# A change to a kernel

A Trainium2 kernel in raw Bass for eight cores. Each change is traced through the code before it is run; then its result is given, and at the end why.

## The inputs

From the reference program:

~~~python
D_MODEL = 2048
BATCH = 8
SEQ = 2048
DEPTH = 1
N_META = 16
POOL_WIDTH = D_MODEL // 2
POOL_WINDOWS = (2, 4, 8, 16)
N_POOL_GROUPS = len(POOL_WINDOWS)
POOL_GROUP_DIM = POOL_WIDTH // N_POOL_GROUPS
CONV_WIDTH = D_MODEL // 2
CONV_KERNEL = 31
D_FF = 4 * D_MODEL
IN_COLS = POOL_WIDTH + 2 * CONV_WIDTH + 2 * D_MODEL
RMS_EPS = 1e-6
LN_EPS = 1e-5
def setup_inputs(seed: int = 0) -> dict:
    key = jax.random.key(seed)
    ks = jax.random.split(key, 24)
    f32 = jnp.float32
    n = lambda k, shape, s: jax.random.normal(k, shape, f32) * s
    gain = lambda k, shape: 1.0 + 0.05 * jax.random.normal(k, shape, f32)
    return {
        "x": jax.random.normal(ks[0], (BATCH, SEQ, D_MODEL), f32),
        "meta": n(ks[1], (N_META, D_MODEL), 1.0),
        "g_pre_mix": gain(ks[2], (DEPTH, D_MODEL)),
        "w_in": n(ks[3], (DEPTH, D_MODEL, IN_COLS), D_MODEL ** -0.5),
        "w_pool_grp": n(ks[4], (DEPTH, N_POOL_GROUPS, POOL_GROUP_DIM, POOL_GROUP_DIM), POOL_GROUP_DIM ** -0.5),
        "pool_scale": gain(ks[5], (DEPTH, POOL_WIDTH)),
        "w_pool_out": n(ks[6], (DEPTH, POOL_WIDTH, D_MODEL), POOL_WIDTH ** -0.5),
        "w_dw": n(ks[7], (DEPTH, CONV_KERNEL, CONV_WIDTH), CONV_KERNEL ** -0.5),
        "b_dw": n(ks[8], (DEPTH, CONV_WIDTH), 0.02),
        "conv_ln_g": gain(ks[9], (DEPTH, CONV_WIDTH)),
        "conv_ln_b": n(ks[10], (DEPTH, CONV_WIDTH), 0.02),
        "w_conv_out": n(ks[11], (DEPTH, CONV_WIDTH, D_MODEL), CONV_WIDTH ** -0.5),
        "w_o": n(ks[12], (DEPTH, D_MODEL, D_MODEL), D_MODEL ** -0.5),
        "g_post_mix": gain(ks[13], (DEPTH, D_MODEL)),
        "g_pre_mlp": gain(ks[14], (DEPTH, D_MODEL)),
        "w_up": n(ks[15], (DEPTH, D_MODEL, D_FF), D_MODEL ** -0.5),
        "w_down": n(ks[16], (DEPTH, D_FF, D_MODEL), D_FF ** -0.5),
        "g_post_mlp": gain(ks[17], (DEPTH, D_MODEL)),
    }
~~~

## The kernel

This version passes the check below. Parts that the changes do not touch are left out, as marked.

~~~python
import contextlib
import itertools
import numpy as np
import concourse.bass as bass
import concourse.mybir as mybir
from concourse.bass_utils import run_bass_kernel_spmd
F32 = mybir.dt.float32
BF16 = mybir.dt.bfloat16
F16 = mybir.dt.float16
AF = mybir.ActivationFunctionType
ALU = mybir.AluOpType
AX = mybir.AxisListType
# ... lines 13 to 17 left out
TP = 1024
NPASS = SEQ // TP
# ... lines 20 to 37 left out
    def at(self, sem, *step):
        if self.strict:
            return self.value[(sem,) + step]
        return self.value.get((sem,) + step, 1)
# ... lines 42 to 44 left out
    def wait_ge(self, sem, n):
        return self
# ... lines 47 to 50 left out
def build_program():
# ... lines 52 to 63 left out
    w_dn_d = din("w_dn", [32, 128, 4096])
# ... lines 65 to 72 left out
        return nc.alloc_sbuf_tensor_at(f"{name}_{cnt[0]}", list(shape), dt, offset=off).ap()
    ptr = [SB_BASE]
    def room(nbytes):
        at = ptr[0]
        ptr[0] += (nbytes + 31) // 32 * 32
        return at
    cst = sb(room(344 * 4), [128, 344], F32, "cst")
    wdw = cst[:, 0:248]
    gpm, gpl, gqm, gql = (cst[:, 248 + 16 * i:264 + 16 * i] for i in range(4))
    psc, bdw, lng, lnb = (cst[:, 312 + 8 * i:320 + 8 * i] for i in range(4))
    ones_f = sb(room(512), [128, 128], F32, "ones")
    eps = sb(room(12), [128, 3], F32, "eps")
    halo_z = sb(room(480), [128, 8, 15], F32, "haloz")
    halo_a = sb(room(480), [128, 8, 30], BF16, "haloa")
    wgrp = sb(room(4096), [128, 4, 2, 256], BF16, "wgrp")
    R0 = room(4 * 8192)
    U0 = room(32768)
    F0 = room(65536)
    H0 = room(32768)
    A0 = room(8 * 1056 * 2)
    P0 = room(16384)
    S0 = room(22528)
    SLOT_AT = [R0 + 8192 * i for i in range(4)] + [A0, A0 + 8192, P0, P0 + 8192]
    slots = [sb(SLOT_AT[i], [128, 4096], BF16, f"slot{i}") for i in range(8)]
    slots_up = [sb(SLOT_AT[i], [128, 16, 256], F16, f"slotup{i}") for i in range(4)]
    U = sb(U0, [128, 2, 16, 512], BF16, "u")
    raw = sb(A0, [128, 16, 512], BF16, "raw")
    un = sb(U0, [128, 2, 16, 512], F16, "un")
    sm1, sm2, sm4 = (sb(A0 + 8192 * i, [128, 8, 512], F16, f"sm{i}") for i in range(3))
    wsum = [sb(at, [128, 3, 8, 128], F16, "wsum") for at in (A0 + 24576, S0 + 4096)]
    F = sb(F0, [128, 2, 16, 512], F32, "f")
    zx = [sb(F0 + 4160 * i, [128, 1040], F32, f"zx{i}") for i in range(4)]
    gsa = [sb(F0 + 32768 * h, [128, 16, 512], BF16, f"gsa{h}") for h in range(2)]
    gsb = [sb(F0 + 32768 * h + 16384, [128, 16, 512], BF16, f"gsb{h}") for h in range(2)]
    hid = sb(H0, [128, 16, TP], BF16, "hid")
    cc = sb(H0, [128, 8, TP], F32, "cc")
    pB = [[sb(H0 + 4096 * j + 2048 * h, [128, 512], BF16, f"pB{j}_{h}") for j in range(8)] for h in range(2)]
    hsq = sb(H0, [128, 8, 512], F32, "hsq")
    vst = sb(H0 + 16384, [128, 2, TP], F32, "vst")
    sgst = sb(H0 + 24576, [128, 2, TP], F32, "sgst")
    aa = sb(A0, [128, 8, 1056], BF16, "aa")
    pA = sb(P0, [128, 8, TP], BF16, "pA")
    def piece(i, name):
        return sb(S0 + 2048 * i, [128, 512], F32, name)
    acs, acq = piece(0, "acs"), piece(1, "acq")
    csq = [piece(2 + i, f"csq{i}") for i in range(2)]
    sa = [[sb(U0 + 16384 * (1 - h) + 2048 * i, [128, 512], F32, f"sa{h}{i}") for i in range(8)] for h in range(2)]
    idle = piece(4, "idle")
    tb = [piece(6 + i, f"tb{i}") for i in range(2)]
    pt = [sb(S0 + 8192 + 4160 * i, [128, 1040], F32, f"pt{i}") for i in range(2)]
    accY, accH, r_o = piece(8, "accY"), piece(9, "accH"), piece(10, "ro")
    e4 = [piece(i, f"e4{i}") for i in range(2)]
    r_h = [piece(i, f"rh{i}") for i in range(2)]
    snap = [piece(i, f"snap{i}") for i in (5, 6, 7)] + [sb(A0 + 30720, [128, 512], F32, "snapx")] + [
        piece(i, f"snap{i}") for i in (0, 1)]
    hqs = [piece(2 + i, f"hqs{i}") for i in range(3)]
    NRS = 3
    rs = [piece(5 + i, f"rs{i}") for i in range(NRS)]
    x_r = [accY, accH]
    n_r = [r_o, piece(9, "rn1")]
    i_r = [r_o, piece(7, "ri1")]
    xsq0 = [accY, accH]
    metaT = sb(S0 + 2048, [128, 16, 16], F32, "metaT")
    msq = sb(S0 + 3072, [128, 16, 16], F32, "msq")
    vm = sb(S0, [128, 8, 16], F32, "vm")
    sgm = sb(S0 + 512, [128, 8, 16], F32, "sgm")
    uTm = sb(S0 + 1024, [128, 16, 16], BF16, "uTm")
    mss = sb(S0 + 1536, [128, 16], F32, "mss")
    mrt = sb(S0 + 1600, [128, 16], F32, "mrt")
    rowA = [cc[:, i, 0:512] for i in range(8)]
    rowB = [sb(H0 + 16384 + 2048 * i, [128, 512], F32, f"rowB{i}") for i in range(8)]
    rowX = [piece(2 + i, f"rowX{i}") for i in range(3)]
    rowV = [piece(2 + i, f"rowV{i}") for i in range(6)]
    rowU = sb(U0, [128, 16, 512], F32, "rowU")
    banks = [nc.alloc_psum_tensor(f"pb{i}", [128, 512], F32).ap() for i in range(8)]
    GATES = [(kind, t) for t in range(8) for kind in ("ga", "gb") if (kind, t) not in (("gb", 1), ("gb", 2))]
    FRONT = [("v", 0), ("g", 0), ("z", 0), ("z", 1), ("gb", 1), ("gb", 2), ("v", 1), ("g", 1), ("z", 2), ("z", 3), ("v", 2),
             ("g", 2), ("v", 3), ("g", 3)] + GATES
    FULL, LATE = (0, 1, 2, 3, 4, 5), (6, 7)
    IN_AT = {"z": 0, "v": 4, "g": 8, "ga": 12, "gb": 20}
# ... lines 153 to 159 stand in the diff
    def add_tile(name, src, slot):
        i = len(tiles)
        tile_to.append(slots_up[slot].rearrange("p k c -> p (k c)") if name[0] == "up" and name[2] > 0 else slots[slot])
        tile_no[name] = i
        tiles.append(src)
        slot_of.append(slot)
        slot_before.append(users[slot][-1] if users[slot] else None)
        users[slot].append(i)
        slot_use.append(len(users[slot]))
    after_conv, after_pool, after_sums = {}, {}, {}
    HALVED = [w_po_d[i] for i in range(4)] + [w_co_d[i] for i in range(4)] + [w_o_d[i] for i in range(8)]
    for s in range(NPASS):
        ahead = [((kind, s, t), w_in_d[IN_AT[kind] + t]) for kind, t in FRONT]
        for h in range(2):
            for og in range(4):
                ahead += [(("po", s, h, og), w_half_d[og]), (("co", s, h, og), w_half_d[4 + og])]
            if h == 0:
                ahead += [(("wo", s, 0, t), w_half_d[8 + t]) for t in range(8)]
        ring = itertools.cycle(range(4))
        for i, (name, src) in enumerate(ahead):
            add_tile(name, src, i + 2 if s == 0 and i in (4, 5) else next(ring))
        for t in range(8):
            add_tile(("wo", s, 1, t), w_half_d[8 + t], t)
        for q in range(4):
            for t in range(8):
                add_tile(("up", s, q, t), w_up_d[q * 8 + t], t if q == 0 else t % 4)
            for t in range(8):
# ... lines 187 to 193 stand in the diff
            after_pool[tile_no["wo", s, 1, t]] = s
    def cols(s, h):
        return slice(s * TP + h * 512, s * TP + h * 512 + 512)
    def groups(s):
        if s + 1 < NPASS:
            return [(0, 0, 512), (1, 0, 512)]
        return [(0, 0, 512), (1, 0, 256), (1, 256, 256)]
    LAST = NPASS - 1
    T = Counts()
    BK = {}
    with contextlib.ExitStack() as es:
        def semaphore(name):
            return es.enter_context(nc.semaphore("s_" + name))
        mm_done, act_done, dve_done = semaphore("mm_done"), semaphore("act_done"), semaphore("dve_done")
        tile_in = [semaphore(f"tile{i}") for i in range(8)]
        x0_in = [semaphore(f"x0_{i}") for i in range(8)]
        x1_in = [semaphore(f"x1_{i}") for i in range(4)]
        rowA_in = [semaphore(f"rowA{i}") for i in range(8)]
        rowB_in = [semaphore(f"rowB{i}") for i in range(8)]
        rowX_in = [semaphore(f"rowX{i}") for i in range(3)]
        rowV_in = [semaphore(f"rowV{i}") for i in range(6)]
        rowU_in = [semaphore(f"rowU{i}") for i in range(4)]
        h_kept = [semaphore(f"h_kept{i}") for i in range(2)]
        out_kept = [semaphore(f"out_kept{i}") for i in range(2)]
        halved = semaphore("halved")
        cst_in, meta_in, wgrp_in = (semaphore(n) for n in ("cst_in", "meta_in", "wgrp_in"))
        block = es.enter_context(nc.Block())
        def bank_of(*step):
            return banks[BK.get(step, 0)]
        def rowX_no(s, h, k):
            return (s - 1) * 32 + h * 16 + k
        def rowV_no(kind, s, h, k):
            return ((s - 1) * 64 if kind == "U" else s * 64 + 32) + h * 16 + k
        def tensor(e):
            ring = [0]
            freed = [None] * 8
            def take(i, step, by):
                if freed[i] is not None:
                    who, st = freed[i]
                    e.wait_ge(act_done if who == "act" else dve_done, T.at(who, *st))
                freed[i] = (by, step)
                BK[step] = i
                return banks[i]
            def next_bank(step, by):
                i = ring[0] % 6
                ring[0] += 1
                return take(i, step, by)
            def arrive(name):
                i = tile_no[name]
                e.wait_ge(tile_in[slot_of[i]], 16 * slot_use[i])
                return slots[slot_of[i]]
            def leave(name):
                T.value[("mm", "tile", tile_no[name])] = T.now["mm"]
            def group(step, by, w, n, c0, nk, rhs, pace=None, cols_n=512):
                bk = next_bank(step, by)
                for k in range(nk):
                    if pace is not None:
                        pace(k)
                    inst = e.matmul(bk[:, 0:cols_n], lhsT=w[:, k * n + c0:k * n + c0 + 128], rhs=rhs(k), start=(k == 0),
                                    stop=(k == nk - 1))
                inst.then_inc(mm_done, T.up("mm", *step))
            def raw_tile(kind, h, w):
                steps = [(kind, 0, oc, h) for oc in range(2)]
                bks = [next_bank(step, "act" if h == 1 and kind != "z" else "dve") for step in steps]
                for k in range(16):
                    if kind == "v" and h == 1:
                        e.wait_ge(dve_done, T.at("dve", "ux", h, k))
                    elif kind == "v":
                        e.wait_ge(act_done, T.at("act", "ux", h, k))
                    for oc in range(2):
                        inst = e.matmul(bks[oc], lhsT=w[:, k * 256 + oc * 128:k * 256 + oc * 128 + 128], rhs=raw[:, k, :],
                                        start=(k == 0), stop=(k == 15))
                        if k == 15:
                            inst.then_inc(mm_done, T.up("mm", *steps[oc]))
            def meta_group(kind, j, w, c0, i):
                step = ("m" + kind, j)
                bk = take(6 + i, step, "act")
                for k in range(16):
                    inst = e.matmul(bk[:, 0:16], lhsT=w[:, k * 256 + c0:k * 256 + c0 + 128], rhs=uTm[:, k, :],
                                    start=(k == 0), stop=(k == 15))
                inst.then_inc(mm_done, T.up("mm", *step))
            def ones_sum(step, acc, by, bk=6, n=512, c0=0):
                b = take(bk, step, by)
                e.matmul(b[:, c0:c0 + n], lhsT=ones_f, rhs=acc, start=True, stop=True).then_inc(
                    mm_done, T.up("mm", *step))
# ... lines 279 to 284 left out
            def in_tile(kind, s, t, w, halves):
                for h in halves:
                    for oc in range(2):
                        group((kind, s, 2 * t + oc, h), "act", w, 256, oc * 128, 16, lambda k: U[:, h, k, :], u_pace(s, h))
            def in_tile_pairs(kind, s, t, w, n_gate):
                for oc in range(2):
                    for h in range(2):
                        group((kind, s, 2 * t + oc, h), "act", w, 256, oc * 128, 16, lambda k: U[:, h, k, :], u_pace(s, h))
# ... lines 293 to 298 left out
            for s in range(NPASS):
# ... lines 300 to 327 left out
                def group_maps():
                    if s == 0:
                        e.wait_ge(wgrp_in, 16)
                    for g in range(4):
                        e.wait_ge(dve_done, T.at("dve", "dsb", s, 2 * g + 1))
                        for h in range(2):
                            for dj in range(2):
# ... lines 335 to 339 left out
                                inst.then_inc(mm_done, T.up("mm", "grp", s, 2 * g + dj, h))
# ... lines 341 to 372 left out
                def out_tile(h, t):
                    w = arrive(("wo", s, h, t))
                    for oc in range(2):
# ... lines 376 to 378 left out
                        group(("y", s, h, 2 * t + oc), "dve", w, 256, oc * 128, 16, lambda k: U[:, h, k, :], pace)
                    leave(("wo", s, h, t))
                def branches(h):
                    for pr in range(8 + AHEAD):
# ... lines 383 to 387 left out
                        if pr >= AHEAD - 1 and pr - AHEAD + 1 < 8:
                            convolved(h, pr - AHEAD + 1)
# ... lines 390 to 397 left out
                def up_tile(q, t, halves):
                    w = arrive(("up", s, q, t))
                    for oc in range(2):
                        for h in halves:
# ... lines 402 to 404 left out
                            group(("up", s, q, 2 * t + oc, h), "act", w, 256, oc * 128, 16, lambda k: U[:, h, k, :], pace)
# ... lines 406 to 410 left out
                def dn_first(q, steps, w):
                    at = [next_bank(step, "dve") for step, oc, h in steps]
                    for k0, k1 in ((0, 14), (14, 16)):
                        for bk, (step, oc, h) in zip(at, steps):
                            for k in range(k0, k1):
                                e.wait_ge(act_done, T.at("act", "hid", s, q, k, h))
                                inst = e.matmul(bk, lhsT=w[:, k * 256 + oc * 128:k * 256 + oc * 128 + 128],
                                                rhs=hid[:, k, h * 512:(h + 1) * 512], start=(k == 0), stop=(k == 15))
                            if k1 == 16:
                                inst.then_inc(mm_done, T.up("mm", *step))
                def dn_tile(q, t):
                    w = arrive(("dn", s, q, t))
                    if t == 0 and q > 0:
                        dn_first(q, [(("dn", s, q, oc, h), oc, h) for oc in range(2) for h in range(2)], w)
                    else:
                        for oc in range(2):
                            for h in range(2):
                                pace = None
                                if t == 0 and oc == 0:
                                    pace = lambda k: e.wait_ge(dve_done, T.at("dve", "hid", s, q, k, h))
                                group(("dn", s, q, 2 * t + oc, h), "dve", w, 256, oc * 128, 16,
                                      lambda k: hid[:, k, h * 512:(h + 1) * 512], pace)
# ... lines 433 to 436 left out
                    leave(("dn", s, q, t))
                def product(step, by, rhs, w):
# ... lines 439 to 441 left out
                    inst.then_inc(mm_done, T.up("mm", *step))
                def seven(q):
                    for t in range(8):
# ... lines 445 to 456 left out
                        product(("p5", s, q, t), "dve", lambda k: sm1[:, k, :], lambda k: ws[:, 0, k, :])
                        product(("p3", s, q, t), "dve", lambda k: sm4[:, k, :], lambda k: w[:, 8 + k, 128:256])
# ... lines 459 to 475 left out
                for g, (h, c0, n) in enumerate(groups(s)):
                    for t in range(8):
                        w = arrive(("dn", s, 3, t))
                        if t == 0 and g == 0:
                            dn_first(3, [(("dn3", s, g, oc), oc, 0) for oc in range(2)], w)
                        else:
                            for oc in range(2):
                                pace = None
                                if t == 0 and oc == 0 and c0 == 0:
                                    pace = lambda k: e.wait_ge(act_done, T.at("act", "hid", s, 3, k, h))
                                group(("dn3", s, g, 2 * t + oc), "dve", w, 256, oc * 128, 16,
                                      lambda k: hid[:, k, h * 512 + c0:h * 512 + c0 + n], pace, n)
                        leave(("dn", s, 3, t))
# ... lines 489 to 492 left out
            last = len(groups(LAST)) - 1
            h, c0, n = groups(LAST)[last]
            e.wait_ge(dve_done, T.at("dve", "af", LAST, last, 15))
            ones_sum(("NF", LAST, last), (accY, accH)[h][:, c0:c0 + n], "act", 6, n)
        def scalar(e):
            def root(step, dst, n=512, bias=eps[:, 0:1]):
                e.wait_ge(mm_done, T.at("mm", *step))
# ... lines 500 to 525 left out
            def in_evict(kind, s, j, h):
                e.wait_ge(mm_done, T.at("mm", kind, s, j, h))
# ... lines 528 to 558 left out
            def meta_evict(kind, j):
                e.wait_ge(mm_done, T.at("mm", "m" + kind, j))
# ... lines 561 to 589 left out
            for s in range(NPASS):
# ... lines 591 to 595 left out
                def group_evict():
                    for g in range(4):
                        for h in range(2):
                            e.wait_ge(mm_done, T.at("mm", "grp", s, 2 * g + 1, h))
# ... lines 600 to 604 left out
                def raw_copy(kind, held):
                    for j in range(2):
                        e.wait_ge(mm_done, T.at("mm", kind, 0, j, 1))
# ... lines 608 to 676 left out
                def y_evict(h, oc):
                    e.wait_ge(mm_done, T.at("mm", "y", s, h, oc))
# ... lines 679 to 683 left out
                def mlp_in(h, k):
# ... lines 685 to 687 left out
                    e.activation(out=U[:, h, k, :], in_=F[:, h, k, :], func=AF.Copy, scale=gpl[:, k:k + 1]).then_inc(
                        act_done, T.up("act", "u2", s, h, k))
                def h_square(h, k, n):
                    if k == 0:
                        if h == 0:
                            e.wait_ge(mm_done, T.at("mm", "NO", s, 1))
# ... lines 694 to 697 left out
                def relu(q, jj, h, n):
                    e.wait_ge(mm_done, T.at("mm", "up", s, q, jj, h))
# ... lines 700 to 743 left out
                e.wait_ge(dve_done, T.at("dve", "dn", s, 0, 15, 1))
                def relu_square(q, t, oc, h, n):
# ... lines 746 to 750 left out
                    e.activation(out=hid[:, j, h * 512:(h + 1) * 512], in_=snap[n % 6], func=AF.Square).then_inc(
                        act_done, T.up("act", "hid", s, q, j, h))
                    T.value[("act", "snap", s, n)] = T.now["act"]
                for q in range(1, 4):
                    for t in range(8):
                        n = ((q - 1) * 8 + t) * 4
                        e.wait_ge(mm_done, T.at("mm", "p1", s, q, t))
# ... lines 758 to 777 left out
                for g, (h, c0, w) in enumerate(groups(s)):
                    for oc in range(16):
# ... lines 780 to 783 left out
                        if s == LAST:
# ... lines 785 to 789 left out
            last = len(groups(LAST)) - 1
            h, c0, w = groups(LAST)[last]
            root(("NF", LAST, last), e4[h][:, c0:c0 + w], w)
        def vector(e):
# ... lines 794 to 804 left out
            def raw_u(k):
                e.wait_ge(x1_in[k // 4], 16)
                if k == 0:
                    e.wait_ge(mm_done, T.at("mm", "v", 0, 1, 0))
# ... lines 809 to 816 left out
            def scaled(h, k):
                e.scalar_tensor_tensor(out=U[:, h, k, :], in0=F[:, h, k, :], scalar=gpm[:, k:k + 1], in1=i_r[h],
                                       op0=ALU.mult, op1=ALU.mult).then_inc(dve_done, T.up("dve", "u", 0, h, k))
            def raw_evict(kind, h):
                half = slice(h * 512, (h + 1) * 512)
                for j in range(2):
                    e.wait_ge(mm_done, T.at("mm", kind, 0, j, h))
# ... lines 824 to 867 left out
            def tail(s, h, k):
# ... lines 869 to 871 left out
                if k > 0:
                    n = rowV_no("H", s, h, k - 1)
                    e.wait_ge(rowV_in[n % 6], 16 * (n // 6 + 1))
                    e.wait_ge(dve_done, T.at("dve", "fr", s, h, k - 1))
                    add(F[:, h, k - 1, :], F[:, h, k - 1, :], rowV[n % 6], "fin", s, h, k - 1)
            def last_tail(g, i):
                h, c0, w = groups(LAST)[g]
                part = F[:, h, 4 * i:4 * i + 4, c0:c0 + w]
                e.wait_ge(act_done, T.at("act", "fg", LAST, g, 4 * i + 3))
                e.tensor_tensor(out=part, in0=part, in1=e4[h][:, c0:c0 + w].unsqueeze(1).broadcast_to([128, 4, w]),
                                op=ALU.mult).then_inc(dve_done, T.up("dve", "fr", LAST, g, i))
                if c0 == 0:
                    e.wait_ge(rowU_in[i], 16 * (h + 1))
                e.wait_ge(dve_done, T.at("dve", "fr", LAST, g, i))
                add(part, part, rowU[:, 4 * i:4 * i + 4, c0:c0 + w], "fin", LAST, g, i)
            for s in range(NPASS):
# ... lines 888 to 891 left out
                def glu(j):
# ... lines 893 to 897 left out
                    if s == 0 and j == 0:
                        e.wait_ge(mm_done, T.at("mm", "z", 0, 1, 1))
# ... lines 900 to 935 left out
                def pool(j):
                    z = zx[j % 4]
                    if s == 0 and j == 0:
                        e.wait_ge(mm_done, T.at("mm", "tile", tile_no["gb", 0, 2]))
# ... lines 940 to 968 left out
                def ln_stats(h):
                    e.wait_ge(mm_done, T.at("mm", "lnq", s, h))
# ... lines 971 to 987 left out
                def gate_a(h, pr):
                    ring = sa[h]
                    for j in (2 * pr, 2 * pr + 1):
                        e.wait_ge(mm_done, T.at("mm", "ya", s, h, j))
# ... lines 992 to 995 left out
                def gate_b(h, pr):
                    ring = sa[h]
                    for j in (2 * pr, 2 * pr + 1):
                        e.wait_ge(mm_done, T.at("mm", "yb", s, h, j))
# ... lines 1000 to 1003 left out
                    for j in (2 * pr, 2 * pr + 1):
                        e.wait_ge(dve_done, T.at("dve", "yb", s, h, j))
                        add(U[:, h, j, :], tb[j % 2], ring[j % len(ring)], "m", s, h, j)
# ... lines 1007 to 1031 left out
                def square_hid(q, jj, h, n):
                    e.wait_ge(act_done, T.at("act", "up", s, q, jj, h))
                    e.tensor_tensor(out=hid[:, jj, h * 512:(h + 1) * 512], in0=rs[n % NRS], in1=rs[n % NRS],
                                    op=ALU.mult).then_inc(dve_done, T.up("dve", "hid", s, q, jj, h))
# ... lines 1036 to 1079 left out
                for pr in range(AHEAD):
                    gate_a(0, pr)
                for pr in range(8):
                    gate_b(0, pr)
                    if pr + AHEAD < 8:
                        gate_a(0, pr + AHEAD)
# ... lines 1086 to 1107 left out
                for pr in range(AHEAD):
                    gate_a(1, pr)
                inverse(r_o, "NO", s, 0)
                for pr in range(8):
                    gate_b(1, pr)
                    if pr + AHEAD < 8:
                        gate_a(1, pr + AHEAD)
# ... lines 1115 to 1144 left out
                def unit(h, k):
                    if h == 0 and k == 0:
                        e.wait_ge(mm_done, T.at("mm", "up", s, 0, 15, 1))
# ... lines 1148 to 1161 left out
                def w_sum(q, t, i):
                    w, to = slots_up[t % 4], wsum[t % 2]
                    b11, b12, b21, b22 = w[:, 0:8, 0:128], w[:, 0:8, 128:256], w[:, 8:16, 0:128], w[:, 8:16, 128:256]
                    if i == 0:
                        n = tile_no["up", s, q, t]
                        e.wait_ge(tile_in[slot_of[n]], 16 * slot_use[n])
                        if t >= 2:
                            e.wait_ge(mm_done, T.at("mm", "p4", s, q, t - 2))
                        elif q > 1:
                            e.wait_ge(mm_done, T.at("mm", "p4", s, q - 1, t + 6))
# ... lines 1172 to 1176 left out
                def plus(to, a, read, q, t, *step):
                    e.wait_ge(mm_done, T.at("mm", read, s, q, t))
                    add(to, bank_of(read, s, q, t), a, *step)
                def combine(q, t, ahead):
# ... lines 1181 to 1198 left out
                    plus(low, low, "p5", q, t, "low", s, q, t)
                    if n >= 4:
                        e.wait_ge(act_done, T.at("act", "snap", s, n - 3))
                    plus(c22, high, "p5", q, t, "up", s, q, 2 * t + 1, 1)
                    T.value[("dve", "p5", s, q, t)] = T.now.get("dve", 1)
                    if ahead:
                        w_sum(q, t + 1, 3)
                    e.wait_ge(dve_done, T.at("dve", "low", s, q, t))
                    plus(low, low, "p3", q, t, "up", s, q, 2 * t + 1, 0)
                    T.value[("dve", "p3", s, q, t)] = T.now.get("dve", 1)
                    e.wait_ge(dve_done, T.at("dve", "up", s, q, 2 * t + 1, 1))
                    plus(high, high, "p4", q, t, "up", s, q, 2 * t, 1)
                    T.value[("dve", "p4", s, q, t)] = T.now.get("dve", 1)
                for oc in range(16):
                    for k in (2 * oc, 2 * oc + 1):
                        if k < 16:
                            unit(0, k)
                            unit(1, k)
                    for h in range(2):
                        if oc == 0:
                            e.wait_ge(h_kept[h], 16 * (s + 1))
                            e.wait_ge(dve_done, T.at("dve", "r2", s, h))
                        e.wait_ge(mm_done, T.at("mm", "dn", s, 0, oc, h))
                        e.wait_ge(dve_done, T.at("dve", "un", s, h, oc))
                        e.tensor_tensor(out=F[:, h, oc, :], in0=bank_of("dn", s, 0, oc, h), in1=r_2[h],
                                        op=ALU.mult).then_inc(dve_done, T.up("dve", "dn", s, 0, oc, h))
                    if oc == 13:
                        for i in range(4):
                            w_sum(1, 0, i)
                    if oc >= 8:
                        tok_sums(oc - 8)
                for q in range(1, 4):
                    for t in range(8):
                        if q == 1 and t == 0:
                            e.wait_ge(dve_done, T.at("dve", "sm4", s, 7))
                        combine(q, t, t < 7)
                        if q == 2 and t == 1 and s + 1 < NPASS:
                            inverse(n_r[0], "N1", s + 1, 0)
                            inverse(n_r[1], "N1", s + 1, 1)
                    if q < 3:
                        for oc in range(16):
                            if oc == 14:
                                for i in range(4):
                                    w_sum(q + 1, 0, i)
                            for h in range(2):
                                e.wait_ge(mm_done, T.at("mm", "dn", s, q, oc, h))
                                add(F[:, h, oc, :], bank_of("dn", s, q, oc, h), F[:, h, oc, :], "dn", s, q, oc, h)
                                if q == 1 and s + 1 < NPASS:
                                    i = oc * 2 + h
                                    hh, k = i // 16, i % 16
                                    acc = x_r[hh]
                                    e.wait_ge(act_done, T.at("act", "q1", s + 1, hh, k))
                                    if k == 0:
                                        e.tensor_copy(out=acc, in_=banks[7]).then_inc(
                                            dve_done, T.up("dve", "a1", s + 1, hh, 0))
                                    else:
                                        add(acc, banks[7], acc, "a1", s + 1, hh, k)
                def f_sum(g, oc):
                    h, c0, w = groups(s)[g]
                    acc = (accY, accH)[h][:, c0:c0 + w]
                    e.wait_ge(act_done, T.at("act", "fq", s, g, oc))
                    if oc > 0:
                        e.wait_ge(dve_done, T.at("dve", "af", s, g, oc - 1))
                    if oc == 0:
                        e.tensor_copy(out=acc, in_=bank_of("dn3", s, g, oc)[:, 0:w]).then_inc(
                            dve_done, T.up("dve", "af", s, g, oc))
                    else:
                        add(acc, bank_of("dn3", s, g, oc)[:, 0:w], acc, "af", s, g, oc)
                    T.value[("dve", "dn3", s, g, oc)] = T.now.get("dve", 1)
                def next_u(i):
                    h, k = i // 16, i % 16
                    r = rowV_no("U", s + 1, h, k)
                    e.wait_ge(rowV_in[r % 6], 16 * (r // 6 + 1))
                    e.scalar_tensor_tensor(out=U[:, h, k, :], in0=rowV[r % 6], scalar=gpm[:, k:k + 1],
                                           in1=n_r[h], op0=ALU.mult, op1=ALU.mult).then_inc(
                        dve_done, T.up("dve", "u", s + 1, h, k))
                for g, (h, c0, w) in enumerate(groups(s)):
                    for oc in range(17):
                        if oc < 16:
                            part = F[:, h, oc, c0:c0 + w]
                            e.wait_ge(mm_done, T.at("mm", "dn3", s, g, oc))
# ... lines 1280 to 1288 stand in the diff
                        if g > 0 and s < LAST and oc >= 3:
                            tail(s, 0, oc - 3)
                        if g > 0 and s == LAST and oc in (4, 7, 10, 13):
                            last_tail(g - 1, (oc - 4) // 3)
                if s < LAST:
                    for k in range(14, 17):
                        tail(s, 0, k)
            last = len(groups(LAST)) - 1
            h, c0, w = groups(LAST)[last]
            inverse(e4[h][:, c0:c0 + w], "NF", LAST, last)
            for i in range(4):
                last_tail(last, i)
        def gpsimd(e):
            for i, src in enumerate(tiles):
                if i == 0:
                    e.wait_ge(x0_in[4], 16)
                if i == 5:
                    e.dma_start(out=wgrp.rearrange("p a b c -> p (a b c)"), in_=w_grp_d).then_inc(wgrp_in, 16)
                if i == tile_no["po", 0, 0, 0]:
                    e.wait_ge(halved, 16 * len(HALVED))
                if slot_before[i] is not None:
                    e.wait_ge(mm_done, T.at("mm", "tile", slot_before[i]))
                if i in after_conv:
                    for j in (4, 5, 6, 7):
                        e.wait_ge(dve_done, T.at("dve", "tap", after_conv[i], j, 1, KCONV - 1))
# ... lines 1314 to 1320 stand in the diff
        def sync(e):
            e.dma_start(out=cst, in_=cst_d).then_inc(cst_in, 16)
            for g in range(8):
                e.dma_start(out=F[:, 0, 2 * g:2 * g + 2, :],
                            in_=x_d[2 * g:2 * g + 2].rearrange("k p t -> p k t")[:, :, cols(0, 0)]).then_inc(x0_in[g], 16)
            e.dma_start(out=metaT.rearrange("p k t -> p (k t)"), in_=meta_d).then_inc(meta_in, 16)
            e.wait_ge(tile_in[6], 16)
            for g in range(4):
                e.dma_start(out=F[:, 1, 4 * g:4 * g + 4, :],
                            in_=x_d[4 * g:4 * g + 4].rearrange("k p t -> p k t")[:, :, cols(0, 1)]).then_inc(x1_in[g], 16)
            def keep_out(s, h, g):
                e.wait_ge(dve_done, T.at("dve", "fin", s, h, 4 * g + 3))
                e.dma_start(out=out_d[4 * g:4 * g + 4].rearrange("k p t -> p k t")[:, :, cols(s, h)],
                            in_=F[:, h, 4 * g:4 * g + 4, :]).then_inc(out_kept[h], 16)
            def row_x(s, h, k):
                n = rowX_no(s, h, k)
                if n >= 3:
                    e.wait_ge(act_done, T.at("act", "q1", s, (n - 3) % 32 // 16, (n - 3) % 16))
                e.dma_start(out=rowX[n % 3], in_=x_d[k][:, cols(s, h)]).then_inc(rowX_in[n % 3], 16)
            def row_v(kind, s, h, k):
                n = rowV_no(kind, s, h, k)
                if n >= 6:
                    p, at = (n - 6) // 64, (n - 6) % 64
                    if at < 32:
                        e.wait_ge(dve_done, T.at("dve", "u", p + 1, at // 16, at % 16))
                    else:
                        e.wait_ge(dve_done, T.at("dve", "fin", p, at % 32 // 16, at % 16))
                src = x_d if kind == "U" else h_d
                e.dma_start(out=rowV[n % 6], in_=src[k][:, cols(s, h)]).then_inc(rowV_in[n % 6], 16)
            for s in range(NPASS):
                e.wait_ge(mm_done, T.at("mm", "yb", s, 0, 15))
                for k in range(16):
                    if k >= 8:
                        e.wait_ge(dve_done, T.at("dve", "h", s, 0, k - 8))
                    e.dma_start(out=rowA[k % 8], in_=x_d[k][:, cols(s, 0)]).then_inc(rowA_in[k % 8], 16)
                e.wait_ge(mm_done, T.at("mm", "yb", s, 1, 15))
                for k in range(16):
                    if k < 8:
                        e.wait_ge(dve_done, T.at("dve", "h", s, 0, 12 + k // 2))
                    else:
                        e.wait_ge(dve_done, T.at("dve", "h", s, 1, k - 8))
                    e.dma_start(out=rowB[k % 8], in_=x_d[k][:, cols(s, 1)]).then_inc(rowB_in[k % 8], 16)
                e.dma_start(out=h_d.rearrange("k p t -> p k t")[:, :, cols(s, 0)], in_=F[:, 0, :, :]).then_inc(
                    h_kept[0], 16)
                e.wait_ge(dve_done, T.at("dve", "h", s, 1, 15))
                e.dma_start(out=h_d.rearrange("k p t -> p k t")[:, :, cols(s, 1)], in_=F[:, 1, :, :]).then_inc(
                    h_kept[1], 16)
                if s < LAST:
                    e.wait_ge(mm_done, T.at("mm", "p4", s, 1, 7))
                    for h in range(2):
                        for k in range(16):
                            row_x(s + 1, h, k)
                    e.wait_ge(act_done, T.at("act", "hid", s, 3, 14, 1))
                    for h in range(2):
                        for k in range(16):
                            row_v("U", s + 1, h, k)
                    for h in range(2):
                        for k in range(16):
                            row_v("H", s, h, k)
                            if k % 4 == 3 and k > 3:
                                keep_out(s, h, k // 4 - 1)
                        keep_out(s, h, 3)
            e.wait_ge(mm_done, T.at("mm", "p4", LAST, 3, 7))
            def last_rows(h, i):
                e.dma_start(out=rowU[:, 4 * i:4 * i + 4, :],
                            in_=h_d[4 * i:4 * i + 4].rearrange("k p t -> p k t")[:, :, cols(LAST, h)]).then_inc(
                    rowU_in[i], 16)
            for i in range(4):
                last_rows(0, i)
            for g, (h, c0, w) in enumerate(groups(LAST)):
                for i in range(4):
                    e.wait_ge(dve_done, T.at("dve", "fin", LAST, g, i))
                    at = LAST * TP + h * 512 + c0
                    e.dma_start(out=out_d[4 * i:4 * i + 4].rearrange("k p t -> p k t")[:, :, at:at + w],
                                in_=F[:, h, 4 * i:4 * i + 4, c0:c0 + w]).then_inc(out_kept[h], 16)
                    if h == 0:
                        last_rows(1, i)
            e.wait_ge(out_kept[0], 64 * NPASS)
            e.wait_ge(out_kept[1], 64 * NPASS + 64)
        for _ in range(2):
# ... lines 1401 to 1448 left out
~~~

## The check

Each version is built for the chip and then run in the instruction-level simulator with its race detector on. The run must end, and the outputs must be finite and agree with the reference within bounds. A version can fail by a data race, a semaphore race, a deadlock, NaN or inf, wrong values, a read of memory that it has not written, or a refusal by the build. The simulator fills memory that was never written with NaN and refuses most reads of bytes that still belong to an earlier tile.

## Change 1, to the kernel above

~~~diff
--- before.py
+++ after.py
@@ -153,7 +153,7 @@
     RAW, NEXT = FRONT[:3], FRONT[3:6]
     SUMS_AT, ROOT_AT = (15, 2), (15, 3)
     SQUARES_AT = {(3, 3): (0, 1), (8, 3): (2, 3), (12, 0): (4, 5), (15, 0): (6, 7)}
-    AHEAD = 3
+    AHEAD, LAG = 3, 4
     tiles, tile_no, slot_of, slot_use, slot_before = [], {}, [], [], []
     users = [[] for _ in range(8)]
     tile_to = []
@@ -187,7 +187,7 @@
                 add_tile(("dn", s, q, t), w_dn_d[q * 8 + t], t if q == 3 else t % 4)
             if q == 3:
                 for t in range(4, 8):
-                    after_sums[tile_no["dn", s, 3, t]] = s
+                    after_sums[tile_no["dn", s, 3, t]] = s, t
         for t in (4, 5):
             after_conv[tile_no["wo", s, 1, t]] = s
         for t in (6, 7):
@@ -1280,9 +1280,9 @@
                             add(part, bank_of("dn3", s, g, oc)[:, 0:w], part, "dn3", s, g, oc, "sum")
                         if oc > 0:
                             f_sum(g, oc - 1)
-                        if g == 0 and s < LAST and oc < 16:
-                            next_u(2 * oc)
-                            next_u(2 * oc + 1)
+                        if g == 0 and s < LAST and oc >= LAG:
+                            for i in range(3 * (oc - LAG), min(32, 3 * (oc - LAG) + 3)):
+                                next_u(i)
                         if g > 0 and oc == 2:
                             h0, d0, w0 = groups(s)[g - 1]
                             inverse(e4[h0][:, d0:d0 + w0], "NF", s, g - 1)
@@ -1314,7 +1314,13 @@
                 if i in after_pool:
                     e.wait_ge(mm_done, T.at("mm", "ya", after_pool[i], 1, 15))
                 if i in after_sums:
-                    e.wait_ge(act_done, T.at("act", "hid", after_sums[i], 3, 14, 1))
+                    s, t = after_sums[i]
+                    e.wait_ge(mm_done, T.at("mm", "p3" if t == 6 else "p5", s, 3, 7))
+                    if t == 7:
+                        e.wait_ge(act_done, T.at("act", "hid", s, 3, 14, 0))
+                    if t == 5 and s < LAST:
+                        for r in range(rowV_no("U", s + 1, 0, 0), rowV_no("U", s + 1, 0, 6)):
+                            e.wait_ge(rowV_in[r % 6], 16 * (r // 6 + 1))
                 e.dma_start(out=tile_to[i], in_=src).then_inc(tile_in[slot_of[i]], 16)
                 if 8 <= i < 8 + len(HALVED):
                     e.dma_start(out=w_half_d[i - 8], in_=HALVED[i - 8]).then_inc(halved, 16)
~~~

### Trace

1. Hunks in diff order.
   - `AHEAD, LAG = 3, 4`: a new constant.
   - `after_sums[...] = s, t`: a pair for the dn q=3 tiles in slots 4 to 7.
   - `next_u`: three rows per `oc` from `oc = 4`, instead of two from 0. It touches U, `rowV`, `n_r` and the "u" counts.
   - `gpsimd`: the wait on act "hid",3,14,1 becomes mm p5 or p3 of (3,7). Tile 7 adds act "hid",3,14,0, and tile 5 in pass 0 adds waits on `rowV_in[0..5]`.

2. Names. `LAG` and `AHEAD` are locals of `build_program`. `after_sums` is read only in `gpsimd`, where the pair is unpacked into `s, t`; the loop variables `i` and `src` are not overwritten. The keys ("mm","p5",s,3,7) and ("mm","p3",s,3,7) are registered by `product(("p5", s, q, t), ...)` and `product(("p3", ...))`. The key ("act","hid",s,3,14,0) comes from `relu_square`. All exist.

3. Row coverage in `next_u`. At oc=4 the range is 0..2, at oc=5 it is 3..5, at oc=9 it is 15..17, and at oc=13 it is 27..29. At oc=14 it is `range(30, min(32, 33))`, so 30 and 31. At oc=15 and 16 the ranges start at 33 and 36 with end 32 and are empty. All 32 rows occur once, in the same order, before g=1. The "u" counts are renumbered by `T.up`, and waiters use the names.

4. Does the later `next_u` meet an overwritten scale? `n_r[1]` is piece 9, the same bytes as `accH`. `f_sum` writes `accH` only for h=1, first at g=1, oc=1. Rows 16..31 read `n_r[1]` at g=0, oc 9 to 14, and `f_sum(0, ...)` writes `accY`, piece 8. `n_r[0]` is `r_o`, piece 10, and no printed line in g=0 writes it. `inverse` for "NF" comes in g=1. The scales survive.

5. Is U free at row 0? U and `un` share U0. By oc=4 the Vector queue has waited for mm "dn3",0,4, which the tensor queue issues after all products. The skill page on the TensorE says matmuls end in program order, so every read of `un` has ended. The move is later than before, so this is looser in time.

6. Can the lag block PSUM recycling? The dn3 groups use a ring of six banks, freed by ("dve","dn3"). The Vector queue at oc=4 waits for rows 0, 1, 2 of `rowV`. `sync` issues rows 0..5 after act "hid",3,14,1 with no further wait. Row 6 waits for "u",1,0,0, issued at oc=4; row 15 waits for "u",1,0,9, issued at oc=7, while row 15 itself is needed at oc=9. Row 31 needs "u" of row 25, made at oc=12. Within one oc, such as oc=6 with rows 6..8, the waits point at rows 0..2. None points forward. Row H number 32 waits for row 26, also made. No cycle.

7. Tile 5 in pass 0. `rowV_no("U", 1, 0, 0)` is 0 and `rowV_no("U", 1, 0, 6)` is 6, so the waits are `rowV_in[0..5] >= 16`. Could this close a loop? Tile 5 feeds oc=10 and 11. Rows 0..5 need `sync` to pass the `row_x` loop, whose waits are on act "q1" of the q=1 stage, and act "hid",3,14,1. The latter needs the products of q=3, whose weights are up tiles queued earlier on GpSimd. None needs tile 5. In pass 1 `s < LAST` is false. No loop.

8. Semaphore race on `rowV_in[0]`? The second increment comes from row 6, issued after "u",1,0,0, and that operation first waited for `rowV_in[0] >= 16`. Two DMAs on this semaphore are therefore never in flight together, so 16 means that row 0 has landed. The skill page on DMA warns of the shared in-flight case, and that case is absent. A late GpSimd wait sees a larger value, which still implies row 0.

9. Bytes of slots 4 to 7. A0 has 8·1056·2 = 16896 bytes, so P0 = A0+16896 and S0 = A0+33280. Slot 4 is A0+0..8192, exactly `sm1`. Slot 5 is 8192..16384, `sm2`. Slot 6 is 16896..25088: `sm4` (16384..24576) and the first 512 bytes of `wsum[0]` (24576..30720). Slot 7 is 25088..33280: the rest of `wsum[0]` and `snapx` (30720..32768).

10. `sm1` is read by p5, and slot 4 waits for p5(3,7). `sm4` is read by p3, and slot 6 waits for p3(3,7). `sm2` is read by a product in the left-out lines 445 to 456, which precede p5 in program order; completion in order then covers slot 5, unless a product after p3 reads it, which no printed line shows.

11. `wsum[0]` serves even t, so its last use is t=6. `w_sum` guards its reuse by p4 of t-2, which marks p4 as the last reader. p4(3,6) precedes p5(3,7) if `seven` issues each t in turn, as its loop and `combine` suggest. The last t=7 uses `wsum[1]` at S0+4096..10240, outside all four slots. A p4(3,7) still running therefore touches no slot bytes through `wsum`, and `un` lies at U0.

12. `snapx` is `snap[3]`. For q=3, t=7, n = (16+7)·4 = 92, giving indices 92..95, modulo 6: 2, 3, 4, 5. Only 93 uses `snapx`. Is 93 the one that "hid",3,14,0 reads? The four outputs are (14,0), `low` for (15,0), `high` for (14,1) and `c22` for (15,1). The wait `"snap", s, n - 3` before `c22` fits index n+3 = 95. The scalar queue waits for p1 right at the beginning of each t, which fits a copy of p1 into `snap[n]` that becomes `low`; then (14,0) is n+1 = 93. The index lines, 758 to 777 and 1181 to 1198, are left out. If 93 were `low` or `high`, slot 7 could overwrite it before the read. The printed lines favour the matching index but do not settle it.

13. Do the earlier waits also hold? Each tile still waits for mm "tile" of `slot_before`, and queue order puts tiles 4..7 behind tile 3, whose slot was held by up(3,7). S0 pieces are outside the slots. `row_v` keeps its wait on "hid",3,14,1, so `wsum[1]` and the `snap` pieces there stay protected.

14. Weighing: the row schedule is complete, no wait cycle appears, and slots 4 and 6 match their last readers exactly. The riskiest new access is the DMA into slot 7 over `snapx`, closed by the wait on act "hid",3,14,0 if index 93 is that output. The residual risk is a data race there or on `sm2`. A pass is the forecast.

Verdict before the run: it passes the check (chance of passing: 82 in 100).

### Result

The version passed the check. It also gave the right result on a Trainium2 chip.

## Why change 1 passed

A near version read memory that it had not written, or went out of bounds:

~~~text
RuntimeError: Attempt to read data for sbuf tensor sm2_24_66 (id: 29) accessed memory that's potentially conflicting with
  - slot6_13_55 (line 73, 
~~~

From that version to this one:

~~~diff
--- before.py
+++ after.py
@@ -182,16 +182,11 @@
             add_tile(("wo", s, 1, t), w_half_d[8 + t], t)
         for q in range(4):
-            if q == 3:
-                for t in (4, 5):
-                    add_tile(("dn", s, 3, t), w_dn_d[24 + t], t + 2)
             for t in range(8):
                 add_tile(("up", s, q, t), w_up_d[q * 8 + t], t if q == 0 else t % 4)
             for t in range(8):
-                if q < 3 or t < 4:
-                    add_tile(("dn", s, q, t), w_dn_d[q * 8 + t], t % 4)
+                add_tile(("dn", s, q, t), w_dn_d[q * 8 + t], t if q == 3 else t % 4)
             if q == 3:
-                for t in (6, 7):
-                    add_tile(("dn", s, 3, t), w_dn_d[24 + t], t - 2)
-                    after_sums[tile_no["dn", s, 3, t]] = s
+                for t in range(4, 8):
+                    after_sums[tile_no["dn", s, 3, t]] = s, t
         for t in (4, 5):
             after_conv[tile_no["wo", s, 1, t]] = s
@@ -1286,8 +1281,7 @@
                         if oc > 0:
                             f_sum(g, oc - 1)
-                        if s < LAST and (oc >= LAG if g == 0 else oc < LAG - 1):
-                            i = oc - LAG + 17 * g
-                            next_u(2 * i)
-                            next_u(2 * i + 1)
+                        if g == 0 and s < LAST and oc >= LAG:
+                            for i in range(3 * (oc - LAG), min(32, 3 * (oc - LAG) + 3)):
+                                next_u(i)
                         if g > 0 and oc == 2:
                             h0, d0, w0 = groups(s)[g - 1]
@@ -1321,5 +1315,11 @@
                     e.wait_ge(mm_done, T.at("mm", "ya", after_pool[i], 1, 15))
                 if i in after_sums:
-                    e.wait_ge(mm_done, T.at("mm", "p5", after_sums[i], 3, 7))
+                    s, t = after_sums[i]
+                    e.wait_ge(mm_done, T.at("mm", "p3" if t == 6 else "p5", s, 3, 7))
+                    if t == 7:
+                        e.wait_ge(act_done, T.at("act", "hid", s, 3, 14, 0))
+                    if t == 5 and s < LAST:
+                        for r in range(rowV_no("U", s + 1, 0, 0), rowV_no("U", s + 1, 0, 6)):
+                            e.wait_ge(rowV_in[r % 6], 16 * (r // 6 + 1))
                 e.dma_start(out=tile_to[i], in_=src).then_inc(tile_in[slot_of[i]], 16)
                 if 8 <= i < 8 + len(HALVED):
~~~

The easiest break is a dn tile of the last quarter landing on token sums that products still read. The names in the message need decoding: the sums are built with `f"sm{i}"` for `i in range(3)`, so simulator tensor `sm2` is the variable `sm4`, at A0+16384 to 24576. Slot 6 spans A0+16896 to 25088, so 7680 bytes are shared.

In the near version, `add_tile(("dn", s, 3, t), w_dn_d[24 + t], t + 2)` put dn tile 4 in slot 6, queued before the up tiles of q = 3, and outside `after_sums`. Its only slot guard was the wait for the slot's previous user, the up tile 6 of q = 0, yet `product(("p3", s, q, t), ...)` still had to read `sm4` for q = 3. The message names a read of that buffer against `slot6`; that the read is a p3 product of q = 3 follows from the queue order and the printed p3 line, but the message does not print it.

Here all four tiles are queued after the up tiles, and slot 6 waits for `T.at("mm", "p3" if t == 6 else "p5", s, 3, 7)`. The TensorE skill page states that matmuls complete in program order, so this count covers every earlier p3. Slots 4, 5 and 7 wait for p5, and slot 7 also for "hid",3,14,0 because of `snapx`. The rule is from the code's byte layout plus that page. The late `next_u` starts at oc = 4 instead of 0 and ends at oc = 14 instead of 15, so row 0 is later while row 31 is one oc earlier; it still covers rows 0 to 31, all after the products have ended.

The trace in hindsight. The forecast was right. Steps 9 and 13 decided it: the byte map and the queue order, which puts tiles 4 to 7 behind tile 3, whose slot was held by up(3,7); slot 6's wait for p3(3,7) in step 10 names the very pair that the near run hit, but that order already covers it. The "later than before" of step 5 holds for row 0, which it asks about, and not for the last rows. Steps 10, 11 and 12 rested on left-out lines: the product that reads the variable `sm2`, the order of products inside `seven`, and which snapshot index feeds "hid",3,14,0. The pass found no conflict in any of them for this build, and the chip run gave the right result; neither prints the missing lines. The doubts about a wait loop through tile 5 and about the row lag are settled for the build that was run. Step 14 ranked slot 7 riskiest, while the near fault shown was in slot 6; step 10 had closed that one.

To carry over. When prefetches into aliased slots are released earlier, map each slot in bytes onto every buffer it overlaps and check that its wait covers that buffer's last reader. Resolve simulator tensor names through the allocation's format string, since they can differ from the variable names.
